# A change to a kernel

A Trainium2 kernel in raw Bass. Each change is traced through the code before it is run; then its result is given, and at the end why.

## The inputs

From the reference program:

~~~python
D_MODEL = 1024
BATCH = 1
SEQ = 1024
DEPTH = 1
CHUNK = 64
WINDOW = 128
WIN_CHUNKS = WINDOW // CHUNK
HEAD_DIM = 64
N_Q_HEADS = 8
N_KV_HEADS = 2
GQA_GROUP = N_Q_HEADS // N_KV_HEADS
ATTN_WIDTH = N_Q_HEADS * HEAD_DIM
KV_WIDTH = N_KV_HEADS * HEAD_DIM
ROPE_THETA = 10000.0
SSM_WIDTH = D_MODEL // 2
SSM_GROUP = 16
SSM_GROUPS = SSM_WIDTH // SSM_GROUP
SSM_STATE = 64
DT_MIN = 0.001
DT_MAX = 0.1
MEM_LEN = 256
X_HEADS = 4
X_HEAD_DIM = 128
X_WIDTH = X_HEADS * X_HEAD_DIM
N_BRANCH = 3
D_FF = 4 * D_MODEL
EPS = 1e-6
NEG_INF = -1e30
_IN_SIZES = [ATTN_WIDTH, KV_WIDTH, KV_WIDTH, SSM_WIDTH, X_WIDTH, N_BRANCH * D_MODEL]
_IN_SPLITS = [int(v) for v in np.cumsum(_IN_SIZES)[:-1]]
IN_COLS = int(sum(_IN_SIZES))
kernel_name = 'chunk_causal_hybrid_swa_s5_memxattn_block'
~~~

The reference program's inputs, by name, type and shape:

~~~text
x: float32 [1, 1024, 1024]
mem: float32 [1, 256, 1024]
positions: int32 [1, 1024]
g_mix_pre: float32 [1, 1024]
g_mix_post: float32 [1, 1024]
g_mem: float32 [1, 1024]
g_mlp_pre: float32 [1, 1024]
g_mlp_post: float32 [1, 1024]
sinks: float32 [1, 8]
w_in: float32 [1, 1024, 4864]
w_mem_kv: float32 [1, 1024, 1024]
ssm_A_re: float32 [1, 32, 64]
ssm_A_im: float32 [1, 32, 64]
ssm_log_dt: float32 [1, 32]
ssm_B_re: float32 [1, 32, 64, 16]
ssm_B_im: float32 [1, 32, 64, 16]
ssm_C_re: float32 [1, 32, 16, 64]
ssm_C_im: float32 [1, 32, 16, 64]
ssm_D: float32 [1, 512]
w_glu: float32 [1, 512, 1024]
w_branch_attn: float32 [1, 512, 1024]
w_branch_ssm: float32 [1, 512, 1024]
w_branch_mem: float32 [1, 512, 1024]
w_out: float32 [1, 1024, 1024]
w_up: float32 [1, 1024, 4096]
w_down: float32 [1, 4096, 1024]
~~~

## The kernel

This version passes the check below. Parts that the changes do not touch are left out, as marked.

~~~python
from contextlib import ExitStack, contextmanager
import numpy as np
import concourse.bass as bass
from concourse import mybir
P = 128
D = 1024
L = 1024
KT = D // P
NT = L // P
MEM = 256
HD = 64
CH = 64
NCH = L // CH
W512 = 512
BT = W512 // P
XH = 4
DFF = 4096
EPS = 1e-6
STEP = 8
NC8 = L // STEP
NPAIR = 16
SG = 16
ST = 64
RP = 4
C_V, C_U, C_QX, C_G = 640, 768, 1280, 1792
UNIT = 2048
U_MEM, U_QX, U_Q, U_KV, U_U, U_MERGE_A, U_GLU, U_MERGE_M, U_MERGE_S, U_OUT, U_MLP = 0, 4, 6, 8, 10, 23, 25, 27, 29, 31, 35
U_GATE = [9, 12, 13] + list(range(14, 23))
STAGES = [("front", 28), ("spar", 1), ("qx", 8), ("xsc", 16), ("q", 8), ("kv", 4), ("xpv", 24), ("rope", 10), ("vwin", 4),
# ... lines 30 to 33 left out
OUT_ORDER = ["w0", "w1", "w2", "h0", "w3", "h1", "w4", "h2", "w5", "h3", "w6", "h4", "w7", "h5", "h6", "h7"]
FIRST = {}
_n = 0
for _name, _count in STAGES:
    FIRST[_name] = _n
    _n += _count
RSQRT_SEED = float(0x5F3759DF)
MAGIC = 12582912.0
def _chunks_of(value, bits, n):
    out = []
    for _ in range(n - 1):
        e = int(np.floor(np.log2(abs(value))))
        c = float(np.floor(value / 2.0 ** (e - bits + 1)) * 2.0 ** (e - bits + 1))
        out.append(c)
        value -= c
    return out + [float(np.float32(value))]
TWO_PI = _chunks_of(2 * np.pi, 8, 4)
LN2 = _chunks_of(np.log(2.0), 12, 2)
PI_DOWN = float(np.float32(3.1415925))
def pv_event(g, part):
    if part < 2:
        return part if g == 0 else 2 + 3 * (g - 1) + part
    return 4 + 3 * g if g < 7 else 23
LAST_DOWN = [(0, 0), (1, 0), (0, 1), (1, 1)] + [(t, s) for t in range(2, 8) for s in range(2)]
def gate_piece(gp):
    return gp // 16, gp % 16 // 2, gp % 2
def out_event(kind, t, e):
    return FIRST["out"] + 2 * OUT_ORDER.index(f"{kind}{t}") + e
def hybrid_layer(nc, a, out):
    f32, f32r, i32 = mybir.dt.float32, mybir.dt.float32r, mybir.dt.int32
    ALU, ACT, AX = mybir.AluOpType, mybir.ActivationFunctionType, mybir.AxisListType
    add, sub, mul = ALU.add, ALU.subtract, ALU.mult
    ctx = ExitStack()
    with ctx:
        def sb(name, shape, dt=f32, stack=ctx):
            return stack.enter_context(nc.sbuf_tensor(name, shape, dt))
        def sem(name):
            return ctx.enter_context(nc.semaphore(name))
        @contextmanager
        def overlay():
            with ExitStack() as stack:
                yield lambda name, shape, dt=f32: sb(name, shape, dt, stack)
# ... lines 76 to 78 left out
        stat = sb("stat", [P, 8])
        rs = sb("rs", [P, 10])
        sumsq = sb("sumsq", [P, 40])
# ... lines 82 to 92 left out
        tok = sb("tok", [P, 4096])
# ... lines 94 to 103 left out
        scr = sb("scr", [P, 2, 512])
# ... lines 105 to 125 left out
        with overlay() as ov:
# ... lines 127 to 136 left out
            E = ov("E", [P, 2, RP, NC8])
# ... lines 138 to 144 left out
        with overlay() as ov:
            yhi = ov("yhi", [P, BT, L], f32r)
            ylo = ov("ylo", [P, BT, L], f32r)
            acc = ov("acc", [P, KT, L])
        xtile = lambda idx: xst[:, idx % 7, :] if idx % 7 < 3 else tok[:, (idx % 7 - 3) * D:(idx % 7 - 2) * D]
        qwin = tok[:, :].rearrange("p (a n h c) -> p a h n c", a=2, n=NCH, h=2)
        qflat = tok[:, :].rearrange("p (a n x) -> p a n x", a=2, n=NCH)
        uc = tok[:, :].rearrange("p (g i c) -> p g i c", g=32, i=STEP)
        gl = [t[:, :, :, :].rearrange("p a b c -> p (a b) c") for t in (E, v5, z5, xs)]
        craw = z5[:, :, :, :].rearrange("p a r (d x) -> p a r d x", d=2)
        sload = scr[0:NPAIR, 0, 0:384].rearrange("p (a x) -> p a x", a=3)
        y_dram = nc.dram_tensor("y_scratch", (2, BT, P, L), f32, kind="Internal").ap()
        g_dram = nc.dram_tensor("gate_scratch", (3, KT, P, L), f32, kind="Internal").ap()
        x1_dram = nc.dram_tensor("x1_scratch", (L, D), f32, kind="Internal").ap()
        banks = [ctx.enter_context(nc.psum_tensor(f"bank{b}", [P, 512], f32)) for b in range(8)]
# ... lines 160 to 162 left out
        w_hi, w_lo = sem("w_hi"), sem("w_lo")
        consts = sem("consts")
        gains_in, gain2_in = sem("gains_in"), sem("gain2_in")
        pos_in = sem("pos_in")
        sinks_in = sem("sinks_in")
        mem_in = [sem(f"mem_in{s}") for s in range(2)]
        tile_in = [sem(f"tile_in{s}") for s in range(7)]
        square_sum = sem("square_sum")
        h_made = sem("h_made")
        split_hi = sem("split_hi")
        trig_arg, trig_done = sem("trig_arg"), sem("trig_done")
        x_exp, x_prob = sem("x_exp"), sem("x_prob")
        s_exp, s_prob, sink_arg, sink_exp = sem("s_exp"), sem("s_prob"), sem("sink_arg"), sem("sink_exp")
        rope_done = sem("rope_done")
        y_sent = [sem(f"y_sent{s}") for s in range(2)]
        g_sent = [sem(f"g_sent{s}") for s in range(2)]
        gate_in = [sem(f"gate_in{s}") for s in range(4)]
        y_loaded = [sem(f"y_loaded{s}") for s in range(4)]
        y_hi, y_lo = sem("y_hi"), sem("y_lo")
        s5_in, s5_small_in = sem("s5_in"), sem("s5_small_in")
        s5_near, s5_dt = sem("s5_near"), sem("s5_dt")
        s5_trig, s5_trig_done = sem("s5_trig"), sem("s5_trig_done")
        s5_x, s5_ca, s5_xs, s5_du, gelu_done = sem("s5_x"), sem("s5_ca"), sem("s5_xs"), sem("s5_du"), sem("gelu_done")
        acc_zero = sem("acc_zero")
        merged = sem("merged")
        m_hi, m_lo = sem("m_hi"), sem("m_lo")
        post_gains = sem("post_gains")
        x_back, x1_made, x1_sent, h2_made = [sem("x_back0"), sem("x_back1")], sem("x1_made"), sem("x1_sent"), sem("h2_made")
        sq_o, sq_x = sem("sq_o"), sem("sq_x")
        f_sq, f_hi, f_lo = sem("f_sq"), sem("f_hi"), sem("f_lo")
        acc_done = sem("acc_done")
        last_gain = sem("last_gain")
        x1_back = [sem(f"x1_back{s}") for s in range(3)]
        out_made, out_sent = sem("out_made"), [sem(f"out_sent{s}") for s in range(3)]
        chain = sem("chain")
        block = ctx.enter_context(nc.Block())
        def wait_free(eng, n, it=0, per=0):
            if n >= 8:
                eng.wait_ge(bank_free[n % 8], n // 8 + it * (per // 8))
        def wait_full(eng, n, it=0, per=0):
            eng.wait_ge(bank_full[n % 8], n // 8 + 1 + it * (per // 8))
        def wait_taken(eng, n, it=0, per=0):
            eng.wait_ge(bank_free[n % 8], n // 8 + 1 + it * (per // 8))
        def parts(u):
            if u in (U_OUT + 2, U_OUT + 3):
                h = slice(2 * (u - U_OUT - 2), 2 * (u - U_OUT - 2) + 2)
                return [y[:, h, :].rearrange("p a b -> p (a b)") for y in (yhi, ylo)]
            return [w[:, u % 2, :] for w in (whi, wlo)]
        def prep_hi(act, u, n_before, it=0, per=0, ev=0):
            dmas = 2 * (u // 2 + 1) + (2 if u >= U_Q else 0)
            act.wait_ge(w_loaded[u % 2], 16 * dmas + it * (16 * per))
            if n_before is not None:
                wait_full(act, n_before, it, ev)
            nc.scalar.activation(parts(u)[0], raw[:, u % 2, :], ACT.Copy).then_inc(w_hi, 1)
        def prep_lo(dve, u, it=0, per=0):
            hi, lo = parts(u)
            dve.wait_ge(w_hi, u + 1 + it * per)
            nc.vector.tensor_tensor(lo, raw[:, u % 2, :], hi.bitcast(f32), sub).then_inc(w_lo, 1)
        def wviews(u, kt):
            w = UNIT // kt
            return (whi[:, u % 2, :].rearrange("p (k c) -> p k c", c=w), wlo[:, u % 2, :].rearrange("p (k c) -> p k c", c=w))
        @block.sync
        def _(sp):
            def load(u, pieces, it=0, per=0):
                if u >= 2:
                    sp.wait_ge(w_lo, u - 1 + it * per)
                for dst, src in pieces:
                    sp.dma_start(dst, src).then_inc(w_loaded[u % 2], 16)
            def cols(u, src, kt=KT):
                v = raw[:, u % 2, :].rearrange("p (k c) -> p k c", k=kt)
                s = src.rearrange("(k p) c -> p k c", p=P)
                h = kt // 2
                return [(v[:, 0:h, :], s[:, 0:h, :]), (v[:, h:kt, :], s[:, h:kt, :])]
            for idx in range(2):
                sp.dma_start(xst[:, idx, :], a["mem"][0][idx * P:(idx + 1) * P, :]).then_inc(mem_in[idx], 16)
            sp.dma_start(gmem[:, :], a["g_mem"][0].partition_broadcast(P)).then_inc(gains_in, 16)
            w_in = a["w_in"][0]
            for s in range(4):
                load(U_MEM + s, cols(U_MEM + s, a["w_mem_kv"][0][:, s * 256:(s + 1) * 256]))
            for s in range(2):
                load(U_QX + s, cols(U_QX + s, w_in[:, C_QX + s * 256:C_QX + (s + 1) * 256]))
            for s in range(2):
                u = U_Q + s
                v = raw[:, u % 2, :].rearrange("p (k i j c) -> p k i j c", k=KT, i=2, j=2)
                src = w_in[:, 0:512].rearrange("(k p) (j i c) -> p k i j c", p=P, j=2, c=HD)
                load(u, [(v[:, :, i, j, :], src[:, :, 2 * s + i, j, :]) for i in range(2) for j in range(2)])
            load(U_KV, cols(U_KV, w_in[:, 512:768]))
            gate = lambda i: load(U_GATE[i], cols(U_GATE[i], w_in[:, C_G + 256 * i:C_G + 256 * (i + 1)]))
            gate(0)
            for s in range(2):
                load(U_U + s, cols(U_U + s, w_in[512 * s:512 * s + 512, C_U:C_U + W512], BT))
            for i in range(1, 12):
                gate(i)
            for s in range(2):
                u = U_MERGE_A + s
                v = raw[:, u % 2, :].rearrange("p (k c) -> p k c", k=BT)
                load(u, [(v[64 * j:64 * j + 64, :, :], a["w_branch_attn"][0][256 * j:256 * j + 256, s * 512:s * 512 + 512]
                          .rearrange("(k p) c -> p k c", p=HD)) for j in range(2)])
            for s in range(2):
                u = U_GLU + s
                v = raw[:, u % 2, :].rearrange("p (k h c) -> p k h c", k=BT, h=2)
                src = a["w_glu"][0].rearrange("(k p) (h c) -> p k h c", p=P, h=2)
                load(u, [(v[:, :, h, :], src[:, :, h, s * 256:(s + 1) * 256]) for h in range(2)])
            for first, name in ((U_MERGE_M, "w_branch_mem"), (U_MERGE_S, "w_branch_ssm")):
                for s in range(2):
                    load(first + s, cols(first + s, a[name][0][:, s * 512:s * 512 + 512], BT))
            for s, c in enumerate((1, 0, 2, 3)):
                load(U_OUT + s, cols(U_OUT + s, a["w_out"][0][:, c * 256:(c + 1) * 256]))
            up, down = a["w_up"][0], a["w_down"][0]
            with sp.Fori(0, 8) as it:
                for s in range(2):
                    load(U_MLP + s, cols(U_MLP + s, up[:, bass.ds(it * 512 + s * 256, 256)]), it, 4)
                for s in range(2):
                    load(U_MLP + 2 + s, cols(U_MLP + 2 + s, down[bass.ds(it * 512, 512), s * 512:(s + 1) * 512], BT), it, 4)
            for t in range(NT):
                sp.wait_ge(out_made, t + 1)
                sp.dma_start(out[0, t * P:(t + 1) * P, :], tok[:, (1 + t % 3) * D:(2 + t % 3) * D]).then_inc(out_sent[t % 3], 16)
            for s, count in enumerate((3, 3, 2)):
                sp.wait_ge(out_sent[s], 16 * count)
        @block.gpsimd
        def _(pool):
            g = nc.gpsimd
            g.memset(ident[:, :], 0.0).then_inc(consts, 1)
            g.memset(rotm[:, :], 0.0).then_inc(consts, 1)
            g.memset(halfpi[:, :], float(np.float32(np.pi / 2))).then_inc(consts, 1)
            pool.wait_ge(consts, 3)
            g.affine_select(out=ident[:, :], in_=ident[:, :], compare_op=ALU.not_equal, fill=1.0, base=0,
                            pattern=[[-1, P]], channel_multiplier=1).then_inc(consts, 1)
            rv = rotm[:, :].rearrange("p (b h c) -> p b h c", b=2, h=2)
            for h, fill, base in ((0, -1.0, -32), (1, 1.0, 0)):
                g.affine_select(out=rv[:, :, h, :], in_=rv[:, :, h, :], compare_op=ALU.not_equal, fill=fill, base=base,
                                pattern=[[-64, 2], [-1, 32]], channel_multiplier=1).then_inc(consts, 1)
            x = a["x"][0]
            for idx in range(2, 10):
                if idx >= 7:
                    pool.wait_ge(h_made, idx - 6)
                g.dma_start(xtile(idx), x[(idx - 2) * P:(idx - 1) * P, :]).then_inc(tile_in[idx % 7], 16)
                if idx == 2:
                    g.dma_start(gpre[:, :], a["g_mix_pre"][0].partition_broadcast(P)).then_inc(gain2_in, 16)
                if idx == 3:
                    for k, name in enumerate(("ssm_A_re", "ssm_A_im")):
                        g.dma_start(sload[:, k, :], a[name][0].rearrange("(k g) p -> k (g p)", g=2)).then_inc(s5_small_in, 16)
                    g.dma_start(ldt[:, :], a["ssm_log_dt"][0].rearrange("(k g) -> k g", g=2)).then_inc(s5_small_in, 16)
            g.dma_start(yst2[:, :, :].rearrange("p a b -> p (a b)").bitcast(i32),
                        a["positions"][0].partition_broadcast(P)).then_inc(pos_in, 16)
            g.dma_start(stat[:, 7:8], a["inv_freq"]).then_inc(pos_in, 16)
            sk = a["sinks"][0].rearrange("(c h) -> h c", h=2)
            for h in range(2):
                g.dma_start(sinkb[64 * h:64 * h + 64, :], sk[h].partition_broadcast(64), allow_slow_non_contiguous=True).then_inc(sinks_in, 16)
            def gates_out(i):
                for gp in range(4 * i, 4 * i + 4):
                    b, d, h = gate_piece(gp)
                    wait_taken(pool, FIRST[f"g{i}"] + gp % 4)
                    g.dma_start(g_dram[b, d, :, h * 512:h * 512 + 512], scr[:, gp % 2, :]).then_inc(g_sent[gp % 2], 16)
            for q in range(8):
                wait_taken(pool, FIRST["xpv"] + pv_event(q, 2))
# ... lines 319 to 321 left out
            for q in range(8):
                wait_taken(pool, FIRST["spv"] + pv_event(q, 2))
                g.dma_start(y_dram[0, :, :, q * P:(q + 1) * P].rearrange("i p t -> p i t"),
                            yst2[:, q % 2, :].rearrange("p (i t) -> p i t", i=4)).then_inc(y_sent[q % 2], 16)
            for k, name in enumerate(("ssm_B_re", "ssm_B_im")):
                g.dma_start(sB[:, k, :, :], a[name][0].rearrange("(k g) p c -> (g p) k c", g=2)).then_inc(s5_in, 16)
            for k, name in enumerate(("ssm_C_re", "ssm_C_im")):
                for d in range(2):
                    g.dma_start(craw[:, k, :, d, :], a[name][0].rearrange("(r g) o p -> (g o) r p", r=4)).then_inc(s5_in, 16)
# ... lines 331 to 347 left out
            def y_piece(pc):
                if pc >= 4:
                    pool.wait_ge(y_lo, pc - 3)
                b, half, k = pc // 8, pc % 8 // 4, pc % 4
                g.dma_start(yst[:, k, :], y_dram[b, k, :, half * 512:half * 512 + 512]).then_inc(y_loaded[k], 16)
            def gate_back(i):
                if i >= 4:
                    pool.wait_ge(merged, 2 * (i - 3))
                b = (0, 2, 1)[i // 8]
                g.dma_start(tok[:, (i % 4) * L:(i % 4 + 1) * L], g_dram[b, i % 8]).then_inc(gate_in[i % 4], 16)
            for s in range(2):
                pool.wait_ge(y_sent[s], 128)
# ... lines 360 to 383 left out
            def x_load(t):
                g.dma_start(yx[:, t % 2, :], x[t * P:(t + 1) * P, :]).then_inc(x_back[t % 2], 16)
            pool.wait_ge(y_lo, 24)
            x_load(0)
            x_load(1)
            pool.wait_ge(merged, 42)
            g.dma_start(tok[:, 0:D], a["g_mix_post"][0].partition_broadcast(P)).then_inc(post_gains, 16)
            pool.wait_ge(merged, 44)
            g.dma_start(tok[:, D:2 * D], a["g_mlp_pre"][0].partition_broadcast(P)).then_inc(post_gains, 16)
            for t in range(NT):
                pool.wait_ge(x1_made, t + 1)
                g.dma_start(x1_dram[t * P:(t + 1) * P, :], yx[:, t % 2, :]).then_inc(x1_sent, 16)
                if t + 2 < NT:
                    pool.wait_ge(x1_sent, 16 * (t + 1))
                    pool.wait_ge(h2_made, t + 1)
                    x_load(t + 2)
            g.memset(acc[:, :, :], 0.0).then_inc(acc_zero, 1)
            g.dma_start(tok[:, 0:D], a["g_mlp_post"][0].partition_broadcast(P)).then_inc(last_gain, 16)
            pool.wait_ge(x1_sent, 16 * NT)
            pool.wait_ge(h2_made, NT)
            for e in range(2):
                wait_taken(pool, out_event("h", 7, e))
            def x1_load(t):
                g.dma_start(tok[:, (1 + t % 3) * D:(2 + t % 3) * D], x1_dram[t * P:(t + 1) * P, :]).then_inc(x1_back[t % 3], 16)
            for t in range(3):
                x1_load(t)
            for t in range(3, NT):
                pool.wait_ge(out_sent[t % 3], 16 * (t // 3))
                x1_load(t)
        @block.scalar
        def _(act):
            A = nc.scalar
            def copy_out(n, dst, src=None):
                wait_full(act, n)
                A.activation(dst, banks[n % 8][:, :] if src is None else src, ACT.Copy).then_inc(bank_free[n % 8], 1)
            def square(idx):
                if idx < 2:
                    act.wait_ge(mem_in[idx], 16)
                else:
                    act.wait_ge(tile_in[idx % 7], 32 if idx == 9 else 16)
                if idx:
                    act.wait_ge(square_sum, idx)
                A.activation(junk[:, :], xtile(idx), ACT.Square, accum_out=sumsq[:, idx:idx + 1]).then_inc(square_sum, 1)
            def norm_event(idx, e):
                return FIRST["front"] + (2 * idx + e if idx < 2 else 6 + 6 * ((idx - 2) // 2) + 2 * ((idx - 2) % 2) + e)
            def norm_hi(idx):
                for e in range(2):
                    n = norm_event(idx, e)
                    dst = (mThi[:, 4 * e:4 * e + 4, idx * P:(idx + 1) * P] if idx < 2
                           else hThi[:, 4 * e:4 * e + 4, (idx - 2) * P:(idx - 1) * P])
                    wait_full(act, n)
                    A.activation(dst, banks[n % 8][:, :].rearrange("p (k t) -> p k t", k=4), ACT.Copy).then_inc(split_hi, 1)
# ... lines 436 to 462 left out
            for s in range(2):
# ... lines 464 to 469 left out
                if s == 0:
                    act.wait_ge(trig_arg, 1)
                    act.wait_ge(consts, 6)
                    A.activation(cosT[:, :], cosT[:, :], ACT.Sin, scale=-1.0, bias=halfpi[:, 0:1]).then_inc(trig_done, 1)
                    A.activation(sinT[:, :], sinT[:, :], ACT.Sin).then_inc(trig_done, 1)
            act.wait_ge(s5_trig, 1)
            A.activation(small[:, 5, :], small[:, 5, :], ACT.Sin, scale=-1.0, bias=halfpi[:, 0:1]).then_inc(s5_trig_done, 1)
            A.activation(small[:, 4, :], small[:, 4, :], ACT.Sin).then_inc(s5_trig_done, 1)
            for e in range(16):
# ... lines 479 to 496 left out
            for e in range(4):
                copy_out(FIRST["vwin"] + e, vwin[:, 4 * e:4 * e + 4, :].rearrange("p n d -> p (n d)"))
            def gates(i, between=None):
                n0 = FIRST[f"g{i}"]
                prep_hi(act, U_GATE[i] + 1, n0 - 1)
                if between:
                    between()
                for gp in range(4 * i, 4 * i + 4):
                    n = n0 + gp % 4
                    if gp >= 2:
                        act.wait_ge(g_sent[gp % 2], 16 * (gp // 2))
                    wait_full(act, n)
                    A.activation(scr[:, gp % 2, :], banks[n % 8][:, :], ACT.Sigmoid).then_inc(bank_free[n % 8], 1)
            gates(0)
            for e in range(16):
# ... lines 512 to 553 left out
            def y_piece(pc, hi):
                half, k = pc % 8 // 4, pc % 4
                act.wait_ge(y_loaded[k], 16 * (pc // 4 + 1))
                A.activation(hi[:, k, half * 512:half * 512 + 512], yst[:, k, :], ACT.Copy).then_inc(y_hi, 1)
            def gelu():
                for e in range(2):
                    wait_taken(act, FIRST["s5y3"] + e)
                for r in range(4):
                    A.activation(gl[r].rearrange("p i (g c) -> p g i c", c=SG), uc[:, 8 * r:8 * r + 8, :, :],
                                 ACT.Gelu_apprx_tanh).then_inc(gelu_done, 1)
                for pc in range(8):
                    y_piece(pc, yhi)
# ... lines 566 to 577 left out
            for s in range(2):
                n0 = FIRST["glu"] + 8 * s
                prep_hi(act, U_GLU + s + 1, n0 - 1)
                for j in range(4):
                    n = n0 + 2 * j + 1
                    wait_full(act, n)
                    A.activation(scr[:, j % 2, :], banks[n % 8][:, :], ACT.Sigmoid).then_inc(bank_free[n % 8], 1)
                    wait_taken(act, n - 1)
                    A.activation(yhi[:, 2 * s + j // 2, (j % 2) * 512:(j % 2) * 512 + 512], yst[:, j, :], ACT.Copy).then_inc(y_hi, 1)
            for s in range(2):
                prep_hi(act, U_MERGE_M + s + 1, FIRST["mergeM"] + 8 * s - 1)
            for s in range(2):
                prep_hi(act, U_MERGE_S + s + 1, FIRST["mergeS"] + 8 * s - 1)
                for k in range(4 * s, 4 * s + 4):
                    act.wait_ge(merged, 32 + 2 * k + 2)
                    A.activation(hThi[:, k, :], acc[:, k, :], ACT.Copy).then_inc(m_hi, 1)
            for s in range(1, 4):
                prep_hi(act, U_OUT + s, FIRST["out"] - 1)
            yx = yst[:, :, :].rearrange("p (s a) c -> p s (a c)", s=2)
            flat = scr[:, :, :].rearrange("p a c -> p (a c)")
            squares = {"o": 0, "x": 0}
            def square2(kind, src, column):
                if squares["o"]:
                    act.wait_ge(sq_o, squares["o"])
                if squares["x"]:
                    act.wait_ge(sq_x, squares["x"])
                squares[kind] += 1
                A.activation(flat, src, ACT.Square, accum_out=sumsq[:, column:column + 1]).then_inc(sq_o if kind == "o" else sq_x, 1)
            def square_o(t):
                square2("o", acc[:, t, :], 10 + t)
            def h2_hi(t):
                for e in range(2):
                    n = out_event("h", t, e)
                    wait_full(act, n)
                    A.activation(hThi[:, 4 * e:4 * e + 4, t * P:(t + 1) * P],
                                 banks[n % 8][:, :].rearrange("p (k t) -> p k t", k=4), ACT.Copy).then_inc(split_hi, 1)
            def square_x(t):
                act.wait_ge(x1_made, t + 1)
                square2("x", yx[:, t % 2, :], 18 + t)
            for step in OUT_ORDER:
                t = int(step[1])
                if step[0] == "w":
                    for e in range(2):
                        copy_out(out_event("w", t, e), acc[:, t, e * 512:e * 512 + 512])
                        if t == 7 and e == 0:
                            prep_hi(act, U_MLP, out_event("w", 7, 0))
                    for e in range(2):
                        wait_taken(act, out_event("w", t, e))
                    square_o(t)
                    if t:
                        square_x(t - 1)
                else:
                    h2_hi(t)
                    if t == 5:
                        square_x(NT - 1)
            def mlp(it, first, last):
                for s in range(2):
                    n0 = FIRST["mlp"] + 4 * s
                    prep_hi(act, U_MLP + s + 1, out_event("w", 7, 0) if first and s == 0 else n0 - 1, it, 4, 24)
                    for j in range(4):
                        n, pc = n0 + j, 4 * s + j
                        wait_full(act, n, it, 24)
                        A.activation(scr[:, pc % 2, :], banks[n % 8][:, :], ACT.Relu).then_inc(bank_free[n % 8], 1)
                        act.wait_ge(f_sq, it * 8 + pc + 1)
                        A.activation(yhi[:, 2 * s + j % 2, (j // 2) * 512:(j // 2) * 512 + 512], yst[:, pc % 4, :],
                                     ACT.Copy).then_inc(f_hi, 1)
                prep_hi(act, U_MLP + 3, FIRST["mlp"] + 7, it, 4, 24)
                if not last:
                    prep_hi(act, U_MLP + 4, FIRST["mlp"] + 15, it, 4, 24)
            mlp(0, True, False)
            with act.Fori(1, 7) as it:
                mlp(it, False, False)
            mlp(7, False, True)
            for t in range(NT):
                act.wait_ge(acc_done, t + 1)
                square2("o", acc[:, t, :], 26 + t)
        @block.vector
        def _(dve):
            V = nc.vector
            issued = [0]
            def mark(ins):
                issued[0] += 1
                ins.then_inc(chain, 1)
            def settle():
                dve.wait_ge(chain, issued[0])
            def do(ins):
                mark(ins)
                settle()
            def rstd(src):
                mark(V.tensor_scalar(stat[:, 0:1], src, 1.0 / D, EPS, mul, add))
                mark(V.tensor_scalar(stat[:, 3:4], src, -0.5 / D, -0.5 * EPS, mul, add))
                settle()
                do(V.tensor_scalar(stat[:, 1:2].bitcast(i32), stat[:, 0:1].bitcast(i32), -0.5, RSQRT_SEED, mul, add))
                for _ in range(3):
                    do(V.scalar_tensor_tensor(out=stat[:, 2:3], in0=stat[:, 1:2], scalar=stat[:, 3:4], in1=stat[:, 1:2], op0=mul, op1=mul))
                    do(V.scalar_tensor_tensor(out=stat[:, 1:2], in0=stat[:, 2:3], scalar=1.5, in1=stat[:, 1:2], op0=add, op1=mul))
            def reduce_angle(x, k):
                do(V.tensor_scalar(k, x, float(np.float32(1 / (2 * np.pi))), MAGIC, mul, add))
                do(V.tensor_scalar(k, k, MAGIC, None, sub))
                for c in TWO_PI:
                    do(V.scalar_tensor_tensor(out=x, in0=k, scalar=-c, in1=x, op0=mul, op1=add))
                do(V.tensor_scalar(x, x, PI_DOWN, -PI_DOWN, ALU.min, ALU.max))
                do(V.scalar_tensor_tensor(out=k, in0=x, scalar=-1.0, in1=x, op0=mul, op1=ALU.max))
            def cmul(o, x, y, t):
                mark(V.tensor_tensor(t[0], x[0], y[0], mul))
                mark(V.tensor_tensor(t[1], x[1], y[1], mul))
                mark(V.tensor_tensor(t[2], x[0], y[1], mul))
                mark(V.tensor_tensor(t[3], x[1], y[0], mul))
                settle()
                mark(V.tensor_tensor(o[0], t[0], t[1], sub))
                mark(V.tensor_tensor(o[1], t[2], t[3], add))
                settle()
            def norm_event(idx, e):
                return FIRST["front"] + (2 * idx + e if idx < 2 else 6 + 6 * ((idx - 2) // 2) + 2 * ((idx - 2) % 2) + e)
            def rstd2(pair):
                c = slice(2 * pair, 2 * pair + 2)
                y, v, nv, t = rs[:, c], stat[:, 0:2], stat[:, 2:4], stat[:, 4:6]
                dve.wait_ge(square_sum, 2 * pair + 2)
                mark(V.tensor_scalar(v, sumsq[:, c], 1.0 / D, EPS, mul, add))
                mark(V.tensor_scalar(nv, sumsq[:, c], -0.5 / D, -0.5 * EPS, mul, add))
                settle()
                do(V.tensor_scalar(y.bitcast(i32), v.bitcast(i32), -0.5, RSQRT_SEED, mul, add))
                for _ in range(3):
                    do(V.tensor_tensor(t, y, y, mul))
                    do(V.tensor_tensor(t, t, nv, mul))
                    do(V.scalar_tensor_tensor(out=y, in0=t, scalar=1.5, in1=y, op0=add, op1=mul))
            def norm_h(idx):
                if idx >= 2:
                    for e in range(2):
                        wait_full(dve, norm_event(idx - 2, e))
                if idx in (0, 2):
                    dve.wait_ge(gain2_in if idx else gains_in, 16)
                V.scalar_tensor_tensor(out=hst[:, idx % 2, :], in0=xtile(idx), scalar=rs[:, idx:idx + 1],
                                       in1=(gmem if idx < 2 else gpre)[:, :], op0=mul, op1=mul).then_inc(h_made, 1)
            def norm_lo(idx):
                for e in range(2):
                    n = norm_event(idx, e)
                    sl = (slice(None), slice(4 * e, 4 * e + 4), slice((idx % 2) * P, (idx % 2) * P + P) if idx < 2
                          else slice((idx - 2) * P, (idx - 1) * P))
                    hi, lo = (mThi, mTlo) if idx < 2 else (hThi, hTlo)
                    dve.wait_ge(split_hi, 2 * idx + e + 1)
                    V.tensor_tensor(lo[sl], banks[n % 8][:, :].rearrange("p (k t) -> p k t", k=4), hi[sl].bitcast(f32), sub)\
                        .then_inc(bank_free[n % 8], 1)
# ... lines 721 to 740 left out
            dve.wait_ge(h_made, 10)
            do(V.tensor_scalar(sinT[:, :], yst2[:, :, :].rearrange("p a b -> p (a b)").bitcast(i32), stat[:, 7:8], None, mul))
            reduce_angle(sinT[:, :], cosT[:, :])
            dve.sem_inc(trig_arg, 1)
            sm = [small[:, k, :] for k in range(12)]
            def exp_exact(o, x, t):
                k, r, pw = t
                do(V.tensor_scalar(r, x, 200.0, -200.0, ALU.min, ALU.max))
                do(V.tensor_scalar(k, r, float(np.float32(1 / np.log(2.0))), MAGIC, mul, add))
                do(V.tensor_scalar(k, k, MAGIC, None, sub))
                do(V.tensor_scalar(k, k, 128.0, -127.0, ALU.min, ALU.max))
# ... lines 752 to 770 left out
            XS = float(P) ** -0.5
# ... lines 772 to 780 left out
            def x_normalise(e):
                pe2 = prob[:, e, :].rearrange("p (h m) -> p h m", h=2)
                d2 = den[:, 2 * e:2 * e + 2]
                dve.wait_ge(x_exp, e + 1)
                do(V.reduce_sum(d2, pe2, AX.X))
                do(V.reciprocal(d2, d2))
                V.tensor_tensor(pe2, pe2, d2.unsqueeze(2).to_broadcast([P, 2, MEM]), mul).then_inc(x_prob, 1)
# ... lines 788 to 840 left out
            for e in range(10):
# ... lines 842 to 848 left out
                settle()
                V.tensor_tensor(qk, qk, by_chunk(scr[:, e % 2, :]), add).then_inc(rope_done, 1)
                dve.sem_inc(bank_free[n % 8], 1)
            prep_lo(dve, U_GATE[0] + 1)
            SS = float(HD) ** -0.5
# ... lines 854 to 909 left out
            def make_x(r):
                pr = slice(RP * r, RP * r + RP)
                if r:
                    dve.wait_ge(s5_near, 6 * r)
                cmul([Xp[:, ri, :, 0:P].rearrange("p a (b c) -> p a b c", b=8) for ri in range(2)],
                     [pwR[:, ri, pr, :].unsqueeze(3).to_broadcast([P, RP, 8, SG]) for ri in range(2)],
                     [Bb[:, ri, pr, :].unsqueeze(2).to_broadcast([P, RP, 8, SG]) for ri in range(2)], t512)
                dve.sem_inc(s5_x, 1)
# ... lines 918 to 920 left out
            for r in range(4):
# ... lines 922 to 973 left out
                for e in range(2):
                    n = FIRST[f"s5y{r}"] + e
                    dst = uc[:, 8 * r + 4 * e:8 * r + 4 * e + 4, :, :].rearrange("p g i o -> p (g i o)")
                    wait_full(dve, n)
                    V.tensor_tensor(dst, banks[n % 8][:, :], dst, add).then_inc(bank_free[n % 8], 1)
            prep_lo(dve, U_GATE[11] + 1)
            def y_piece(pc, hi, lo):
                half, k = pc % 8 // 4, pc % 4
                h = slice(half * 512, half * 512 + 512)
                dve.wait_ge(y_hi, pc + 1)
                V.tensor_tensor(lo[:, k, h], yst[:, k, :], hi[:, k, h].bitcast(f32), sub).then_inc(y_lo, 1)
# ... lines 985 to 1004 left out
            for s in range(2):
                prep_lo(dve, U_GLU + s + 1)
                for j in range(4):
# ... lines 1008 to 1010 left out
                    wait_taken(dve, n + 1)
                    V.tensor_tensor(yst[:, j, :], banks[n % 8][:, :], scr[:, j % 2, :], mul).then_inc(bank_free[n % 8], 1)
                    dve.wait_ge(y_hi, 16 + 4 * s + j + 1)
                    V.tensor_tensor(ylo[:, 2 * s + j // 2, h], yst[:, j, :], yhi[:, 2 * s + j // 2, h].bitcast(f32), sub).then_inc(y_lo, 1)
            def m_lo_part(k):
                dve.wait_ge(m_hi, k + 1)
                V.tensor_tensor(hTlo[:, k, :], acc[:, k, :], hThi[:, k, :].bitcast(f32), sub).then_inc(m_lo, 1)
            for b, (stage, u) in enumerate((("mergeM", U_MERGE_M), ("mergeS", U_MERGE_S))):
                dve.wait_ge(merged, 16 * (b + 1))
                for s in range(2):
                    prep_lo(dve, u + s + 1)
                    for j in range(8):
# ... lines 1023 to 1028 left out
                        wait_taken(dve, n)
                        V.tensor_tensor(acc[:, d, h], acc[:, d, h], scr[:, j % 2, :], add).then_inc(merged, 1)
                        if b and j % 2 and d:
                            m_lo_part(d - 1)
            m_lo_part(KT - 1)
            for s in range(1, 4):
                prep_lo(dve, U_OUT + s)
            yx = yst[:, :, :].rearrange("p (s a) c -> p s (a c)", s=2)
            def residual(t):
                for e in range(2):
                    wait_taken(dve, out_event("w", t, e))
                scaled = acc[:, (t + 4) % NT, :]
                mark(V.tensor_tensor(scaled, acc[:, t, :], tok[:, 0:D], mul))
                dve.wait_ge(sq_o, t + 1)
                rstd(sumsq[:, 10 + t:11 + t])
                dve.wait_ge(x_back[t % 2], 16 * (t // 2 + 1))
                V.scalar_tensor_tensor(out=yx[:, t % 2, :], in0=scaled, scalar=stat[:, 1:2], in1=yx[:, t % 2, :], op0=mul, op1=add)\
                    .then_inc(x1_made, 1)
            def h2(t):
                dve.wait_ge(sq_x, t + 1)
                if t >= 2:
                    wait_full(dve, out_event("h", t - 2, 0))
                    wait_full(dve, out_event("h", t - 2, 1))
                rstd(sumsq[:, 18 + t:19 + t])
                V.scalar_tensor_tensor(out=tok[:, (2 + t % 2) * D:(3 + t % 2) * D], in0=yx[:, t % 2, :], scalar=stat[:, 1:2],
                                       in1=tok[:, D:2 * D], op0=mul, op1=mul).then_inc(h2_made, 1)
            def h2_lo(t):
                for e in range(2):
                    n = out_event("h", t, e)
                    sl = (slice(None), slice(4 * e, 4 * e + 4), slice(t * P, (t + 1) * P))
                    dve.wait_ge(split_hi, 28 + 2 * t + e + 1)
                    V.tensor_tensor(hTlo[sl], banks[n % 8][:, :].rearrange("p (k t) -> p k t", k=4), hThi[sl].bitcast(f32), sub)\
                        .then_inc(bank_free[n % 8], 1)
            dve.wait_ge(post_gains, 32)
            for step in OUT_ORDER:
# ... lines 1064 to 1070 left out
                else:
                    h2_lo(t)
                    if t == 5:
                        h2(NT - 1)
            dve.wait_ge(x1_sent, 16 * NT)
            def mlp(it, first, last):
                for s in range(2):
                    prep_lo(dve, U_MLP + s + 1, it, 4)
                    for j in range(4):
                        n, pc = FIRST["mlp"] + 4 * s + j, 4 * s + j
                        ct, h = 2 * s + j % 2, slice((j // 2) * 512, (j // 2) * 512 + 512)
                        wait_taken(dve, n, it, 24)
                        V.tensor_tensor(yst[:, pc % 4, :], scr[:, pc % 2, :], scr[:, pc % 2, :], mul).then_inc(f_sq, 1)
                        dve.wait_ge(f_hi, it * 8 + pc + 1)
                        V.tensor_tensor(ylo[:, ct, h], yst[:, pc % 4, :], yhi[:, ct, h].bitcast(f32), sub).then_inc(f_lo, 1)
                prep_lo(dve, U_MLP + 3, it, 4)
                if last:
                    return
                for s in range(2):
                    if s:
                        prep_lo(dve, U_MLP + 4, it, 4)
                    for t in range(NT):
                        n = FIRST["mlp"] + 8 + 8 * s + t
                        h = slice(s * 512, s * 512 + 512)
                        wait_full(dve, n, it, 24)
                        if s == 0 and t == 0:
                            dve.wait_ge(acc_zero, 1)
                        V.tensor_tensor(acc[:, t, h], banks[n % 8][:, :], acc[:, t, h], add).then_inc(bank_free[n % 8], 1)
            mlp(0, True, False)
            with dve.Fori(1, 7) as it:
                mlp(it, False, False)
            mlp(7, False, True)
            def scale(t):
                mark(V.tensor_tensor(yx[:, t % 2, :], acc[:, t, :], tok[:, 0:D], mul))
            def finish(t):
                xt = tok[:, (1 + t % 3) * D:(2 + t % 3) * D]
                dve.wait_ge(sq_o, NT + t + 1)
                rstd(sumsq[:, 26 + t:27 + t])
                dve.wait_ge(x1_back[t % 3], 16 * (t // 3 + 1))
                V.scalar_tensor_tensor(out=xt, in0=yx[:, t % 2, :], scalar=stat[:, 1:2], in1=xt, op0=mul, op1=add).then_inc(out_made, 1)
            dve.wait_ge(last_gain, 16)
            n_last = FIRST["mlp"] + 24 * 7 + 8
            for i, (t, s) in enumerate(LAST_DOWN):
                n, h = n_last + i, slice(s * 512, s * 512 + 512)
                wait_full(dve, n)
                V.tensor_tensor(acc[:, t, h], banks[n % 8][:, :], acc[:, t, h], add).then_inc(bank_free[n % 8], 1)
                if s == 0 and t >= 2:
                    finish(t - 1)
                if s == 1:
                    wait_taken(dve, n)
                    wait_taken(dve, n_last + LAST_DOWN.index((t, 0)))
                    dve.sem_inc(acc_done, 1)
                    scale(t)
                    if t == 1:
                        finish(0)
            finish(NT - 1)
        @block.tensor
        def _(pe):
            T = nc.tensor
            def product(dst, lhs, rhs, kt, start=True, stop=True, ready=None):
                for k in range(kt):
                    if ready:
                        ready(k)
                    for i, (p, q) in enumerate(((0, 0), (0, 1), (1, 0))):
                        ins = T.matmul(dst, lhs(k)[p], rhs(k)[q], start=start and k == 0 and i == 0,
                                       stop=stop and k == kt - 1 and i == 2)
                return ins
            def unit(u, it=0, per=0):
                pe.wait_ge(w_lo, u + 1 + it * per)
            def norm_event(idx, e):
                return FIRST["front"] + (2 * idx + e if idx < 2 else 6 + 6 * ((idx - 2) // 2) + 2 * ((idx - 2) % 2) + e)
            def transposes(n, srcs, dsts=None):
                wait_free(pe, n)
                for i, src in enumerate(srcs):
                    ins = T.transpose(banks[n % 8][:, i * P:i * P + P] if dsts is None else dsts[i], src, ident[:, :])
                ins.then_inc(bank_full[n % 8], 1)
            def norm_transposes(idx):
                pe.wait_ge(h_made, idx + 1)
                for e in range(2):
                    transposes(norm_event(idx, e), [hst[:, idx % 2, (4 * e + i) * P:(4 * e + i + 1) * P] for i in range(4)])
            hT = lambda sl: (lambda k: (hThi[:, k, sl], hTlo[:, k, sl]))
            half = lambda h: slice(h * 512, h * 512 + 512)
            pe.wait_ge(consts, 6)
            norm_transposes(0)
            norm_transposes(1)
            for idx in range(2):
                for e in range(2):
                    wait_taken(pe, norm_event(idx, e))
            for s in range(4):
# ... lines 1160 to 1162 left out
                for i in range(2):
                    n = n0 + i
                    c = slice(i * P, i * P + P)
                    wait_free(pe, n)
                    if s < 2:
# ... lines 1168 to 1175 left out
            def project(u, n0):
                unit(u)
                w = [v.rearrange("p k (i c) -> p k i c", i=2) for v in wviews(u, KT)]
                for j in range(4):
                    n = n0 + j
                    wait_free(pe, n)
                    product(banks[n % 8][:, :], lambda k: (w[0][:, k, j // 2], w[1][:, k, j // 2]), hT(half(j % 2)), KT)\
                        .then_inc(bank_full[n % 8], 1)
# ... lines 1184 to 1192 left out
            for s in range(2):
                project(U_QX + s, FIRST["qx"] + 4 * s)
            tokq = tok[:, :].rearrange("p (i t) -> p i t", i=4)
            for n in range(FIRST["qx"], FIRST["qx"] + 8):
                wait_taken(pe, n)
# ... lines 1198 to 1209 left out
            def x_transposes(q):
                h, hf = q // 2, q % 2
                for m in range(2):
                    c = (h % 2) * 256 + m * P
                    transposes(FIRST["xpv"] + pv_event(q, m), [prob[:, 2 * (4 * hf + t) + h // 2, c:c + P] for t in range(4)])
# ... lines 1215 to 1268 left out
            def s_transposes(q):
                for nn in range(2):
                    n = FIRST["spv"] + pv_event(q, nn)
                    nk = 64 if q == 0 and nn == 0 else P
                    transposes(n, [prob[:, 2 * q + ja // 2, (2 * nn + ja % 2) * P:(2 * nn + ja % 2) * P + nk] for ja in range(4)],
                               [banks[n % 8][0:nk, ja * P:ja * P + P] for ja in range(4)])
# ... lines 1275 to 1352 left out
            def branch(stage, first, rhs, pieces):
                for s in range(2):
                    unit(first + s)
                    hi, lo = wviews(first + s, BT)
                    for j in range(8):
                        n = FIRST[stage] + 8 * s + j
                        c = slice((j // 2) * P, (j // 2) * P + P)
                        wait_free(pe, n)
                        if s == 0 and j == 0:
                            pe.wait_ge(y_lo, pieces)
                        product(banks[n % 8][:, :], lambda k: (hi[:, k, c], lo[:, k, c]), rhs(half(j % 2)), BT).then_inc(bank_full[n % 8], 1)
# ... lines 1364 to 1380 left out
            for e, s, number in ((0, 1, 0), (0, 0, 1), (1, 0, 2), (1, 1, 3)):
                unit(U_OUT + number)
                w = kept if e else ring
                for t in range(2):
                    n = out_event("w", t, e)
                    if number % 2 == 0:
                        wait_free(pe, n)
                    ready = (lambda k: pe.wait_ge(m_lo, k + 1)) if number == 0 and t == 0 else None
                    ins = product(banks[n % 8][:, s * 256:s * 256 + 256], hT(slice(t * P, t * P + P)),
                                  lambda k: (w[0][:, k, s, :], w[1][:, k, s, :]), KT, ready=ready)
                    if number % 2:
                        ins.then_inc(bank_full[n % 8], 1)
            def w_out(t, e):
                n = out_event("w", t, e)
                w = kept if e else ring
                wait_free(pe, n)
                product(banks[n % 8][:, :].rearrange("p (s c) -> p s c", s=2), hT(slice(t * P, t * P + P)),
                        lambda k: (w[0][:, k, :, :], w[1][:, k, :, :]), KT).then_inc(bank_full[n % 8], 1)
            def h2_transposes(t):
                pe.wait_ge(h2_made, t + 1)
                for e in range(2):
                    c = (2 + t % 2) * D + 4 * e * P
                    transposes(out_event("h", t, e), [tok[:, c + i * P:c + i * P + P] for i in range(4)])
# ... lines 1404 to 1410 left out
            for t in range(4):
                for e in range(2):
                    wait_taken(pe, out_event("h", t, e))
            def mlp(it, first, last):
                for s in range(2):
                    u = U_MLP + s
                    unit(u, it, 4)
                    hi, lo = wviews(u, KT)
                    for j in range(4):
                        n = FIRST["mlp"] + 4 * s + j
                        c = slice((j % 2) * P, (j % 2) * P + P)
                        if first and s == 0 and j == 2:
                            for t in range(5, NT):
                                h2_transposes(t)
                            for t in range(4, NT):
                                for e in range(2):
                                    wait_taken(pe, out_event("h", t, e))
                        wait_free(pe, n, it, 24)
                        product(banks[n % 8][:, :], lambda k: (hi[:, k, c], lo[:, k, c]), hT(half(j // 2)), KT).then_inc(bank_full[n % 8], 1)
                down = [(t, s) for s in range(2) for t in range(NT)] if not last else LAST_DOWN
                for i, (t, s) in enumerate(down):
                    n = FIRST["mlp"] + 8 + i
                    if (t, s) in ((0, 0), (0, 1)):
                        unit(U_MLP + 2 + s, it, 4)
                    hi, lo = wviews(U_MLP + 2 + s, BT)
                    wait_free(pe, n, it, 24)
                    if s == 0 and t in (0, 4):
                        pe.wait_ge(f_lo, it * 8 + (6 if t == 0 else 8))
                    product(banks[n % 8][:, :], yT(slice(t * P, t * P + P)), lambda k: (hi[:, k, :], lo[:, k, :]), BT)\
                        .then_inc(bank_full[n % 8], 1)
# ... lines 1441 to 1444 left out
_INS = ["x", "mem", "positions", "g_mix_pre", "g_mix_post", "g_mem", "g_mlp_pre", "g_mlp_post", "sinks", "w_in", "w_mem_kv",
        "ssm_A_re", "ssm_A_im", "ssm_log_dt", "ssm_B_re", "ssm_B_im", "ssm_C_re", "ssm_C_im", "ssm_D", "w_glu",
        "w_branch_attn", "w_branch_ssm", "w_branch_mem", "w_out", "w_up", "w_down"]
def kernel(**inputs):
# ... lines 1449 to 1457 left out
    arrays["inv_freq"] = _np.tile(freq, P // (HD // 2)).reshape(P, 1)
    feed = {}
    for name, arr in arrays.items():
        feed[f"in_{name}_dram"] = arr
        args[name] = nc.dram_tensor(f"in_{name}_dram", arr.shape, _mybir.dt.from_np(arr.dtype), kind="ExternalInput").ap()
    out = nc.dram_tensor("out_0_dram", (1, L, D), _mybir.dt.float32, kind="ExternalOutput").ap()
# ... lines 1464 to 1467 left out
~~~

## The check

Each version is built for the chip and then run in the instruction-level simulator with its race detector on. The run must end, and the outputs must be finite and agree with the reference within bounds. A version can fail by a data race, a semaphore race, a deadlock, NaN or inf, wrong values, a read of memory that it has not written, or a refusal by the build. The simulator fills memory that was never written with NaN and refuses most reads of bytes that still belong to an earlier tile.

## Change 1, to the kernel above

~~~diff
--- before.py
+++ after.py
@@ -190,7 +190,7 @@
         x_back, x1_made, x1_sent, h2_made = [sem("x_back0"), sem("x_back1")], sem("x1_made"), sem("x1_sent"), sem("h2_made")
         sq_o, sq_x = sem("sq_o"), sem("sq_x")
         f_sq, f_hi, f_lo = sem("f_sq"), sem("f_hi"), sem("f_lo")
-        acc_done = sem("acc_done")
+        sq_f = sem("sq_f")
         last_gain = sem("last_gain")
         x1_back = [sem(f"x1_back{s}") for s in range(3)]
         out_made, out_sent = sem("out_made"), [sem(f"out_sent{s}") for s in range(3)]
@@ -276,8 +276,13 @@
                     load(U_MLP + 2 + s, cols(U_MLP + 2 + s, down[bass.ds(it * 512, 512), s * 512:(s + 1) * 512], BT), it, 4)
             for t in range(NT):
                 sp.wait_ge(out_made, t + 1)
-                sp.dma_start(out[0, t * P:(t + 1) * P, :], tok[:, (1 + t % 3) * D:(2 + t % 3) * D]).then_inc(out_sent[t % 3], 16)
-            for s, count in enumerate((3, 3, 2)):
+                if t < NT - 1:
+                    sp.dma_start(out[0, t * P:(t + 1) * P, :], tok[:, (1 + t % 3) * D:(2 + t % 3) * D]).then_inc(out_sent[t % 3], 16)
+            c = (1 + (NT - 1) % 3) * D
+            sp.dma_start(out[0, (NT - 1) * P:, 0:512], tok[:, c:c + 512]).then_inc(out_sent[1], 16)
+            sp.wait_ge(out_made, NT + 1)
+            sp.dma_start(out[0, (NT - 1) * P:, 512:D], tok[:, c + 512:c + D]).then_inc(out_sent[1], 16)
+            for s, count in enumerate((3, 4, 2)):
                 sp.wait_ge(out_sent[s], 16 * count)
         @block.gpsimd
         def _(pool):
@@ -648,9 +653,17 @@
             with act.Fori(1, 7) as it:
                 mlp(it, False, False)
             mlp(7, False, True)
-            for t in range(NT):
-                act.wait_ge(acc_done, t + 1)
-                square2("o", acc[:, t, :], 26 + t)
+            n_last = FIRST["mlp"] + 24 * 7 + 8
+            for i, (t, s) in enumerate(LAST_DOWN):
+                wait_taken(act, n_last + i)
+                if i < 2:
+                    act.wait_ge(sq_o, NT)
+                    act.wait_ge(sq_x, NT)
+                else:
+                    act.wait_ge(sq_f, i - 1)
+                column = (26 if s == 0 else 10) + t
+                A.activation(scr[:, i % 2, :], acc[:, t, s * 512:s * 512 + 512], ACT.Square,
+                             accum_out=sumsq[:, column:column + 1]).then_inc(sq_f, 1)
         @block.vector
         def _(dve):
             V = nc.vector
@@ -663,14 +676,16 @@
             def do(ins):
                 mark(ins)
                 settle()
+            def newton():
+                do(V.tensor_scalar(stat[:, 1:2].bitcast(i32), stat[:, 0:1].bitcast(i32), -0.5, RSQRT_SEED, mul, add))
+                for _ in range(3):
+                    do(V.scalar_tensor_tensor(out=stat[:, 2:3], in0=stat[:, 1:2], scalar=stat[:, 3:4], in1=stat[:, 1:2], op0=mul, op1=mul))
+                    do(V.scalar_tensor_tensor(out=stat[:, 1:2], in0=stat[:, 2:3], scalar=1.5, in1=stat[:, 1:2], op0=add, op1=mul))
             def rstd(src):
                 mark(V.tensor_scalar(stat[:, 0:1], src, 1.0 / D, EPS, mul, add))
                 mark(V.tensor_scalar(stat[:, 3:4], src, -0.5 / D, -0.5 * EPS, mul, add))
                 settle()
-                do(V.tensor_scalar(stat[:, 1:2].bitcast(i32), stat[:, 0:1].bitcast(i32), -0.5, RSQRT_SEED, mul, add))
-                for _ in range(3):
-                    do(V.scalar_tensor_tensor(out=stat[:, 2:3], in0=stat[:, 1:2], scalar=stat[:, 3:4], in1=stat[:, 1:2], op0=mul, op1=mul))
-                    do(V.scalar_tensor_tensor(out=stat[:, 1:2], in0=stat[:, 2:3], scalar=1.5, in1=stat[:, 1:2], op0=add, op1=mul))
+                newton()
             def reduce_angle(x, k):
                 do(V.tensor_scalar(k, x, float(np.float32(1 / (2 * np.pi))), MAGIC, mul, add))
                 do(V.tensor_scalar(k, k, MAGIC, None, sub))
@@ -1100,30 +1115,30 @@
             with dve.Fori(1, 7) as it:
                 mlp(it, False, False)
             mlp(7, False, True)
-            def scale(t):
-                mark(V.tensor_tensor(yx[:, t % 2, :], acc[:, t, :], tok[:, 0:D], mul))
             def finish(t):
                 xt = tok[:, (1 + t % 3) * D:(2 + t % 3) * D]
-                dve.wait_ge(sq_o, NT + t + 1)
-                rstd(sumsq[:, 26 + t:27 + t])
+                dve.wait_ge(sq_f, max(LAST_DOWN.index((t, 0)), LAST_DOWN.index((t, 1))) + 1)
+                do(V.scalar_tensor_tensor(out=stat[:, 0:1], in0=sumsq[:, 26 + t:27 + t], scalar=D * EPS, in1=sumsq[:, 10 + t:11 + t],
+                                          op0=add, op1=add))
+                do(V.tensor_scalar(stat[:, 3:4], stat[:, 0:1], -0.5, None, mul))
+                newton()
                 dve.wait_ge(x1_back[t % 3], 16 * (t // 3 + 1))
-                V.scalar_tensor_tensor(out=xt, in0=yx[:, t % 2, :], scalar=stat[:, 1:2], in1=xt, op0=mul, op1=add).then_inc(out_made, 1)
+                for h in ([slice(0, D)] if t < NT - 1 else [slice(0, 512), slice(512, D)]):
+                    V.scalar_tensor_tensor(out=xt[:, h], in0=yx[:, t % 2, h], scalar=stat[:, 1:2], in1=xt[:, h], op0=mul, op1=add)\
+                        .then_inc(out_made, 1)
             dve.wait_ge(last_gain, 16)
             n_last = FIRST["mlp"] + 24 * 7 + 8
             for i, (t, s) in enumerate(LAST_DOWN):
                 n, h = n_last + i, slice(s * 512, s * 512 + 512)
                 wait_full(dve, n)
                 V.tensor_tensor(acc[:, t, h], banks[n % 8][:, :], acc[:, t, h], add).then_inc(bank_free[n % 8], 1)
-                if s == 0 and t >= 2:
-                    finish(t - 1)
-                if s == 1:
-                    wait_taken(dve, n)
-                    wait_taken(dve, n_last + LAST_DOWN.index((t, 0)))
-                    dve.sem_inc(acc_done, 1)
-                    scale(t)
+                wait_taken(dve, n)
+                mark(V.scalar_tensor_tensor(out=yx[:, t % 2, h], in0=acc[:, t, h], scalar=float(D) ** 0.5, in1=tok[:, h],
+                                            op0=mul, op1=mul))
+                if s == 1 and t:
+                    finish(t)
                     if t == 1:
                         finish(0)
-            finish(NT - 1)
         @block.tensor
         def _(pe):
             T = nc.tensor
~~~

### Trace

1. The hunks, in order.
   - Semaphores: `acc_done` goes and `sq_f` comes.
   - Sync tail: tiles 0 to 6 are stored whole. Tile 7 goes in two halves on `out_sent[1]`, with waits at `out_made` 8 and 9. The final counts become 3, 4, 2.
   - Scalar tail: eight whole-row squares become sixteen half-row squares. Junk goes to `scr[:, i % 2, :]`, sums go to `sumsq` columns 26+t and 10+t, and `sq_f` is incremented.
   - Vector: `newton()` is split out of `rstd`.
   - Vector tail: `scale` is gone. The half-row product goes to `yx[:, t % 2, h]` with factor sqrt(D). `finish` waits on `sq_f`, forms its sum from two columns, and splits tile 7. The calls are reordered to `finish(t)` at s == 1 with t nonzero, then `finish(0)` inside `if t == 1`.

2. `acc_done`. Its only increment was in the removed lines of the vector loop and its only wait was in the removed scalar loop. Nothing printed still names it, and `sq_f` is created before use.

3. Scalar squares: is `acc` ready for each read?
   - The reads follow `wait_taken(act, n_last + i)`. `n_last` = FIRST["mlp"] + 176, and the vector add of event i increments `bank_free[n % 8]` on completion.
   - At i = 0, 8 and 15 each wait names its own event's count. Later adds write other (t, s) slices, so the read is ordered.
   - The vector product reads the same `acc` slice at the same time, and two reads do not conflict.

4. Junk buffer `scr`.
   - Square i overwrites the half used by square i-2 and waits `sq_f` >= i-1, which is reached when squares 0 to i-2 are done. For i = 2 that is 1; for i = 15 it is 14.
   - The earlier users are the Relu pieces of `mlp(7)`. The vector engine read them before `f_sq` reached 64, a value the scalar engine waited for inside `mlp`.
   - For i < 2, `sq_o` and `sq_x` >= 8 are met by the eight `square_o` and eight `square_x` calls.

5. `sumsq` columns.
   - LAST_DOWN with s == 0 writes 26 to 33, and s == 1 writes 10 to 17. The tensor is 40 wide.
   - Columns 10 to 17 were read by `residual`, long before the adds that the scalar engine waits for. No write overlaps those reads.

6. Does `finish` see both sums?
   - It waits for `max(index) + 1`. For t = 1 the indices are 1 and 3, so it waits for 4.
   - For t = 0 they are 0 and 2, so 3. For t = 7 they are 14 and 15, so 16.
   - The scalar engine needs only the adds already issued to get there, so no cycle forms.

7. Arithmetic.
   - `stat[:, 0:1]` = ss0 + D*EPS + ss1, and `stat[:, 3:4]` is -0.5 times that. `newton` yields 1/sqrt(ss + D*EPS).
   - `yx` carries sqrt(D), so the product is 1/sqrt(ss/D + EPS). This agrees with the old formula.
   - The operands of the two sum operations are fp32 in SBUF with immediates, which the vector engine accepts. Each dependent step uses `do`, so it is settled. The Trainium skill's VectorE page warns that a dependent vector read needs a semaphore; these have one.

8. `yx` products.
   - Each follows `wait_taken(dve, n)` for its own add, so the `acc` read is ordered. Each is marked in `chain`.
   - `finish` begins with `do(...)`, whose settle waits for `issued[0]`, including both half products. The final read of `yx` is covered.
   - Tile t+2 rewrites the slot of tile t only after `finish(t)` has been issued. For slot 0 at (2, 0), the add of event 4 sits between the reader in `finish(0)` and the write, and the write waits for that add to complete. The vector queue is strict FIFO and does not start the next operation until the pipe empties.

9. Tile 7 halves and `out_sent[1]`.
   - Tiles 1 and 4 bring it to 32, and `x1_load(7)` waits for 16*(7//3) = 32 before its slot is rewritten.
   - The halves then add 32, and the final wait is 64. Nothing waits on a value between 32 and 64, so the two transfers in flight cannot confuse a wait.
   - The first half is stored at `out_made` >= 8 and the second at 9.

10. Order of `finish` calls against the sync queue, by hand.
    - i = 0 (0,0), i = 1 (1,0) and i = 2 (0,1) call nothing, because t is 0 or s is 0.
    - i = 3 is (1,1): `if s == 1 and t:` holds, so `finish(1)` runs first, then `if t == 1: finish(0)`.
    - The next calls are `finish(2)` at i = 5, up to `finish(7)` at i = 15.
    - The sequence is therefore 1, 0, 2, 3, ..., 7. Before the change it was 0 at i = 3 and 1 at i = 4.

11. Does the sync engine tolerate tile 1 first?
    - It runs `for t in range(NT): sp.wait_ge(out_made, t + 1)`. At t = 0 it waits for 1.
    - `finish(1)` raises `out_made` to 1 after writing `tok[:, 2D:3D]`.
    - The sync engine then issues the store of tile 0 from `tok[:, D:2D]`, which still holds x1 as loaded by `x1_load(0)`.
    - `finish(0)` writes exactly that slice afterwards, in `V.scalar_tensor_tensor(out=xt[:, h] ...)`. Before it come two sum operations and seven Newton operations.
    - The only wait of `finish(0)` on this slot is `x1_back[0]` >= 16, which concerns the load. Nothing orders the DMA read against this write.

12. Could a later line close it?
    - `out_sent[0]` is waited on only by the gpsimd queue and at the end of the sync queue, never by the vector engine. The overlap stays open.
    - There is a second effect. When `out_sent[0]` reaches 16 for the early store, gpsimd issues `x1_load(3)` into the same `tok[:, D:2D]`, also unordered with `finish(0)`.
    - Tile 1 is safe: its store waits for 2, after both. Tiles 2 to 7 line up with their counts.

13. Which failure is met first? The store of tile 0 and the vector write of its source are unordered on every schedule, since the wait of 1 is met by the wrong tile's increment. Without a detector, tile 0 would come out as bare x1, which is wrong values. With the race detector on, the conflicting access is reported when it occurs, before the comparison. All `out_made` increments come from one engine in order, so this is not a semaphore race. No wait is left unmet. The forecast is a data race on `tok[:, D:2D]`.

Verdict before the run: it fails with a data race (chance of passing: 3 in 100).

### Result

The version failed with a data race.

~~~text
RaceCondition: Single-core race (core 0)
WRITE(tok) without proper synchronization with prior op READ(tok) that updates out_sent0 to 16, but this WRITE only waited on out_sent0 >= 0. The prior op is SDMA packets on HWDGE queue of SP (qSPDynamicHW) engines 0,1,2,3,4,5,6,7,8,9,10,11,12,13,14,15 (#141 on engine 0).
Prior Instruction I-224 :  SP DMACopy wait:S[out_made]>=1 out=[dt.float32@out_0_dram_set:[[1024, 128], [1, 1024]]] in=[dt.float32@tok_set+1024:[[4096, 128], [1, 1024]]] queue=qSPDynamicHW mode=Copy oob_is_err=True cce_op=AluOpType.bypass single_packet=False ant_dge_precooked=True  update:S[out_sent0]+=16
Current Instruction I-4197 : DVE TensorScalarPtr wait:S[x1_back0]>=16 out=[dt.float32@tok_set+1024:[[4096, 128], [1, 1024]]] in=[dt.float32@yst_set:[[2048, 128], [1, 1024]], dt.float32@stat_set+1:[[8, 128], [1, 1]], dt.float32@tok_set+1024:[[4096, 128], [1, 1024]]] op0=AluOpType.mult reverse0=False op1=AluOpType.add reverse1=False apply_transpose=False is_tensor_scalar_addr=False is_scalar_tensor_tensor=True is_tensor_tensor_scan=False negate_second_output=False  update:S[out_made]++1
~~~

## Trying a fix

Step 11 found it: I-224 stores `tok` from 1024 once `out_made` is 1, an increment of `finish(1)`, and I-4197 is the later write of `finish(0)` to that slice. The repair must make tile 0 the first increment.

~~~diff
--- before.py
+++ after.py
@@ -1137,7 +1137,7 @@
                                             op0=mul, op1=mul))
                 if s == 1 and t:
-                    finish(t)
                     if t == 1:
                         finish(0)
+                    finish(t)
         @block.tensor
         def _(pe):
~~~

The calls now run 0, 1, ..., 7, so each `out_made` count names the tile that sync stores, and `x1_load(3)` follows a store of finished data. At event 3 the waits on `sq_f` are 3 and then 4, both reachable from adds 0 to 3. `yx` slot 0 is still read before event 4 rewrites it. The halves of tile 7 keep counts 8 and 9. A second fault in the new half-row squares or sums is the remaining, small risk. Chance of passing: 93 in 100.

The patched version passed the check.

The pass confirms that the order of the two calls was the fault; the patched version was not run on a chip. It cures the fault, adds no wait and keeps every part of the change. The cause says "The repair must make tile 0 the first increment": that is one cure, since a sync queue that stored tile 1 at count 1 and tile 0 at count 2 would match too.

## Why change 1 failed

The rule comes from the code: a count shared by all tiles names a tile only if the increments come in the order in which `sp.wait_ge(out_made, t + 1)` takes the tiles. Before the change `finish(0)` came at (1, 1) and `finish(1)` at (2, 0), so count 1 meant tile 0.

A chip would be harmed, by the code: the DMA may read the slice while the result is not yet written, so the output of tile 0 can be wrong (not run).

The trace in hindsight. Step 10 found the order 1, 0, 2 and step 11 followed it to the store and the write in the message.

Step 13 is false where it says "tile 0 would come out as bare x1": the DMA and the write race, so the bytes may be x1, the result or a mix.

Step 8 says too much in its last sentence, that the vector queue does not start the next operation until the pipe empties: the Trainium skill's VectorE page says that an operation which is not held starts earlier. Its conclusion does not need that sentence. The write at (2, 0) follows `wait_taken(dve, n)` for an add that was issued after the reader on the in-order queue, and the patched version keeps that arrangement.

Step 12's second effect, `x1_load(3)` against `finish(0)`, is absent from the patched version, where the store that allows this load waits for the increment of `finish(0)`. No message reported it, so it rests on the code alone.

To carry over. When a change reorders calls that raise one shared counter, list the increments in issue order and match each against the buffer that the consumer takes at that count.
